# A change to a kernel

A Trainium2 kernel in raw Bass. Each change is traced through the code before it is run; then its result is given, and at the end why.

## The inputs

From the reference program:

~~~python
D_MODEL = 1024
BATCH = 1
SEQ = 1024
DEPTH = 2
N_MIXERS = 2
EXPAND = 2
D_INNER = EXPAND * D_MODEL
HEAD_SIZE = 64
N_HEADS = D_INNER // HEAD_SIZE
LORA_DECAY = 64
LORA_A = 64
LORA_V = 32
N_LERP = 6
CONV_WIDTH = 3
N_RWKV = (DEPTH + 1) // 2
N_CONV = DEPTH // 2
RMS_EPS = 1e-6
GN_EPS = 64e-5
L2_EPS = 1e-12
DEPTH_2 = 1
D_MIX = D_MODEL
ATT_HEADS = 8
ATT_HEAD_DIM = 64
ATT_WIDTH = ATT_HEADS * ATT_HEAD_DIM
KV_LATENT = 128
IDX_HEADS = 8
IDX_DIM = 32
TOPK_MAX = 256
Q_BLOCK = 128
SSM_WIDTH = D_MIX - ATT_WIDTH
GROUP_CH = 16
N_GROUPS = SSM_WIDTH // GROUP_CH
STATE = 64
DT_MIN = 0.001
DT_MAX = 0.1
LN_EPS = 1e-5
DEEPNORM_ALPHA = (2 * DEPTH_2) ** 0.25
DEEPNORM_BETA = (8 * DEPTH_2) ** -0.25
SPLITS = (ATT_WIDTH, KV_LATENT, IDX_HEADS * IDX_DIM, IDX_DIM, IDX_HEADS, ATT_WIDTH, SSM_WIDTH, SSM_WIDTH)
D_IN = sum(SPLITS)
_drawn_inputs = setup_inputs
def setup_inputs(seed=0):
    out = dict(first_inputs(seed))
    for name, value in second_inputs(seed + 1).items():
        if name != "x":
            out[name + "_2"] = value
    return out
def setup_inputs(seed=0):
    import zlib
    import numpy as np
    out = dict(_drawn_inputs(seed))
    spreads = {}
    factors = {'a_w1': 4.399,
     'a_w2': 4.371,
     'a_lnw': 4.951,
     'a_lnb': 4.961,
     'b_norm': 2.926,
     'final_norm': 2.872,
     'kv_norm_g_2': 8.0,
     'w_uk_2': 3.329,
     'w_uv_2': 2.762,
     'log_dt_2': 64.0,
     'a_re_2': 64.0,
     'a_im_2': 64.0,
     'b_re_2': 64.0,
     'b_im_2': 64.0,
     'c_re_2': 64.0,
     'c_im_2': 64.0,
     'b_glu_2': 64.0,
     'ln_b_2': 5.699}
    for name, (base, spread) in spreads.items():
        noise = np.random.default_rng([zlib.crc32(name.encode()), seed]).standard_normal(out[name].shape)
        drawn = base * np.exp(spread * noise) if base else spread * noise
        out[name] = __import__('jax').numpy.asarray(drawn.astype(out[name].dtype))
    for name, factor in factors.items():
        out[name] = (out[name] * factor).astype(out[name].dtype)
    return out
~~~

## The kernel

This version passes the check below. Parts that the changes do not touch are left out, as marked.

~~~python
import math
from contextlib import ExitStack
import concourse.bass as bass
from concourse import mybir
F32 = mybir.dt.float32
F32R = mybir.dt.float32r
ACT = mybir.ActivationFunctionType
ALU = mybir.AluOpType
P = 128
SEQ = 1024
D = 1024
DI = 2048
ND = D // P
NF = DI // P
HEAD = 64
HALF = 512
NHALF = SEQ // HALF
CH = 64
NCH = 4
PASS = NCH * CH
NPASS = HALF // PASS
CONV = 3
# ... lines 23 to 36 left out
def build_constants(nc, sb, block, s, scratch, base):
    k = dict(base)
    per_head = ("diag", "center", "upper_incl", "upper", "neg16u", "neg16l", "neg32l", "neg64l")
    k.update((n, sb("const_" + n, [P, CH], F32)) for n in per_head)
# ... lines 41 to 44 left out
    def _(pool):
# ... lines 46 to 50 left out
        def select(t, compare, base, pattern, mult, fill, blocks=None):
            v = t[:, :] if blocks is None else t[:, :].rearrange("p (a b) -> p a b", b=blocks)
            step(nc.gpsimd.affine_select(out=v, in_=v, compare_op=compare, fill=fill, base=base,
                                         pattern=pattern, channel_multiplier=mult))
        step(nc.gpsimd.memset(k["ident"][:, :], 0.0))
        select(k["ident"], ALU.not_equal, 0, [[-1, P]], 1, 1.0)
# ... lines 57 to 62 left out
        def by_head(name, src):
            for hd in range(2):
                r = slice(hd * HEAD, (hd + 1) * HEAD)
                step(nc.gpsimd.tensor_copy(k[name][r, :], src[r, r]))
        by_head("diag", k["ident"])
        work = k["work"]
        step(nc.gpsimd.tensor_scalar(work[:, :], k["b64"][:, :], -1.0 / HEAD, 0.0, ALU.mult, ALU.add))
        step(nc.gpsimd.tensor_tensor(work[:, :], k["ident"][:, :], work[:, :], ALU.add))
# ... lines 71 to 89 left out
        nc.gpsimd.memset(k["chunk_keep"][:, 0:PASS:CH], 0.0).then_inc(s["const"], 1)
    return k
def rwkv_block(nc, d, x1t, base):
    with ExitStack() as ctx:
# ... lines 94 to 96 left out
        bank = [ctx.enter_context(nc.psum_tensor(f"a_bank{i}", [P, HALF], F32)) for i in range(8)]
# ... lines 98 to 112 left out
        w_rows, a_rows = slice(0, LORA), slice(LORA, 2 * LORA)
        t = {n: sb("t_" + n, [P, PASS]) for n in ("sg", "Ls", "eN", "eLp", "as", "ksq", "kk", "k2", "y", "ysq", "var", "yn")}
        pair = [{n: sb(f"p{i}_{n}", [P, PASS]) for n in ("eL", "v", "bon", "gs")} for i in range(2)]
        for i in range(2):
            pair[i].update((n, sb(f"p{i}_{n}", [P, NCH, CH])) for n in "BK")
            pair[i]["AR"] = sb(f"p{i}_AR", [P, NCH, 2, CH])
            pair[i]["pc"] = sb(f"p{i}_pc", [P, NVEC])
        trs = sb("trs", [P, 4, NCH, CH])
        tr = {n: trs[:, i, :, :] for i, n in enumerate("ABVK")}
        xtok = sb("xtok", [P, PASS // P, D])
        sc = {n: sb("sc_" + n, [P, NCH, CH]) for n in ("Arb", "Aak", "Ark", "M32", "M64")}
        iv1, iv2, pr12 = (sb(n, [P, 2, NCH, CH]) for n in ("iv_1", "iv_2", "pr_12"))
        iv = {"S1": iv1[:, 0, :, :], "E1": iv1[:, 1, :, :], "S2": iv2[:, 0, :, :], "E2": iv2[:, 1, :, :], "X": sb("iv_X", [P, NCH, CH])}
        iv["Z"], iv["Y"] = iv["S1"], iv["E1"]
        pr = {n: sb("pr_" + n, [P, NCH, CH]) for n in ("W0", "G", "H")}
        pr["P1"], pr["P2"] = pr12[:, 0, :, :], pr12[:, 1, :, :]
        col4 = {n: sb("c4_" + n, [P, NCH]) for n in ("sum", "var", "rstd", "ss", "rinv")}
        dg = sb("dg", [P, NCH, CH])
        ln = sb("ln", [P, 2])
        S4 = sb("S4", [P, NCH + 1, CH])
        S_all = sb("S_all", [P, NF, CH])
# ... lines 134 to 146 left out
        with nc.Block() as block:
            k = build_constants(nc, sb, block, s, [ends[:, 1, i * P:(i + 1) * P] for i in range(4)], base)
            @block.sync
            def _(sp):
                for i, n in enumerate(VEC):
                    src = d[n][0] if n != "a_rk" else d[n][0].rearrange("h n -> (h n)")
                    sp.dma_start(rows1[i * NF:(i + 1) * NF, :], src.rearrange("(r c) -> r c", c=P)).then_inc(s["rows"], 16)
                sp.dma_start(rows2[0:ND, :], d["a_norm"][0].rearrange("(r c) -> r c", c=P)).then_inc(s["rows"], 16)
                sp.dma_start(rows2[ND:7 * ND, :], d["a_mu"][0].rearrange("j (r c) -> (j r) c", c=P)).then_inc(s["rows"], 16)
                sp.dma_start(lwa1[:, :, w_rows], d["a_w1"][0].rearrange("(k q) n -> q k n", q=P)).then_inc(s["lora1"], 16)
                sp.dma_start(lwa1[:, :, a_rows], d["a_a1"][0].rearrange("(k q) n -> q k n", q=P)).then_inc(s["lora1"], 16)
            @block.tensor
            def _(pe):
                pe.wait_ge(s["rows"], 16 * (len(VEC) + 2))
                pe.wait_ge(s["const"], 1)
                nv, nd = len(VEC) * NF, 7 * ND
                nc.tensor.transpose(bank[0][:, 0:nv], rows1[0:nv, :], k["ident"][0:nv, 0:nv]).then_inc(s["pg"], 1)
                nc.tensor.transpose(bank[1][:, 0:nd], rows2[0:nd, :], k["ident"][0:nd, 0:nd]).then_inc(s["pout"], 2)
            @block.vector
            def _(v):
                first = [("x1t0", 16), ("x1t1", 16), ("osb", 2), ("bd", 1), ("gs", 1), ("Yout", 1), ("dve_pass", 1), ("tail", 2), ("Sc", 1), ("py", 1), ("prs", 1), ("var", 1)]
                first = [(s[name], count) for name, count in first]
# ... lines 169 to 174 stand in the diff
                nc.vector.memset(S4[:, 2, :], 0.0).then_inc(s["bv"], 1)
                nc.vector.memset(S4[:, 3, :], 0.0).then_inc(s["xT"], 1)
                nc.vector.memset(S4[:, 4, :], 0.0).then_inc(s["bdR"], 1)
                nc.vector.memset(hlast[:, :], 0.0).then_inc(s["hl"], 1)
                v.wait_ge(s["pout"], 2)
                nc.vector.tensor_copy(dcols[:, :, :].rearrange("p a b -> p (a b)"), bank[1][:, 0:7 * ND])
                nc.vector.tensor_copy(pcols[:, 0:7, :].rearrange("p a b -> p (a b)"), bank[0][:, 0:7 * NF]).then_inc(s["pcols"], 1)
                v.wait_ge(s["pcols"], 1)
                v.wait_ge(s["lora1"], 32)
                for cols, j in ((w_rows, 1), (a_rows, 4)):
                    nc.vector.tensor_tensor(lwa1m[:, :, cols], lwa1[:, :, cols], dcols[:, 1 + j, :].unsqueeze(2).to_broadcast([P, ND, LORA]), ALU.mult)
                nc.vector.tensor_scalar(pcols[:, HW0, :], pcols[:, W0, :], 0.5, None, ALU.mult)
                nc.vector.tensor_scalar(pcols[:, HA0, :], pcols[:, A0, :], 0.5, None, ALU.mult)
                nc.vector.tensor_scalar(pcols[:, OMKA, :], pcols[:, KA, :], -1.0, 1.0, ALU.mult, ALU.add).then_inc(s["pcols"], 1)
            @block.scalar
            def _(act):
# ... lines 191 to 196 stand in the diff
                with eng.Fori(0, NPASS) as q:
                    ps = h * NPASS + q
                    before(ps, h)
                    first(ps * NF, 0, 0, ps)
                    step(ps * NF, 0, 0, q, ps * NF + 1)
                    with eng.Fori(0, NF // 2 - 1) as kk:
                        for i in range(2):
                            n = ps * NF + kk * 2 + (i + 1)
                            step(n, 1 - i, kk * 2 + (i + 1), q, n + 1, kk * 2 + i)
                    step(ps * NF + (NF - 1), 1, NF - 1, q, None, NF - 2)
                after(h)
        with nc.Block() as block:
            @block.sync
            def _(sp):
                def weights(m, p):
                    sp.wait_ge(s["prk"], m + 1)
                    sp.wait_ge(s["lwa2_zero"], 1)
                    sp.dma_start(lwa2[w_rows, 0, :], d["a_w2"][0][:, bass.ds(p * P, P)]).then_inc(s["wk"], 16)
                    sp.dma_start(lwa2[a_rows, 1, :], d["a_a2"][0][:, bass.ds(p * P, P)]).then_inc(s["wk"], 16)
                    sp.dma_start(wt[:, 1, :, :], w_in[1][:, :, bass.ds(p * P, P)]).then_inc(s["wk"], 16)
                    sp.dma_start(wt[:, 0, :, :], w_in[0][:, :, bass.ds(p * P, P)]).then_inc(s["wr"], 16)
# ... lines 218 to 238 left out
            def _(pe):
                mm, ident = nc.tensor.matmul, k["ident"]
                def before(ps, h):
# ... lines 242 to 244 left out
                    for c in range(ND):
                        for b in range(PASS // P):
                            m = nc.tensor.transpose(bank[c][:, b * P:(b + 1) * P], xtok[:, b, c * P:(c + 1) * P], ident[:, :])
                        m.then_inc(s["xT"], 1)
                    for c in range(ND):
                        pe.wait_ge(s["sq"], ps * ND + c + 1)
                        mm(bank[0][:, 0:PASS], k["ones"][:, :], sqt[c % 2][:, :], start=(c == 0), stop=(c == ND - 1)).then_inc(s["sq_used"], 1)
                    m = ps * NF
                    pe.wait_ge(s["wk"], (m + 1) * 48)
                    for c in range(ND):
                        pe.wait_ge(s["xx"], ps * ND + c + 1)
                        h_c, first, last = hT[:, c, 1:PASS + 1], c == 0, c == ND - 1
                        mm(bank[3][:, 0:PASS], lwa1[:, c, :], h_c, start=first, stop=False)
                        mm(bank[3][:, 0:PASS], lwa1m[:, c, :], xx[c % 2][:, :], start=False, stop=last).then_inc(s["lwa_used"], 1)
# ... lines 259 to 264 left out
                def columns_of(o, src, col):
                    for c in range(NCH):
                        for rows in HEADS:
                            r = mm(o[rows, c:c + 1], src[rows, c * CH:(c + 1) * CH], col[rows, 0:1], start=True, stop=True)
                    return r
                def rows_of(o, col):
                    for c in range(NCH):
                        for rows in HEADS:
                            r = mm(o[rows, c * CH:(c + 1) * CH], col[rows, c:c + 1].to_broadcast([HEAD, CH]), ident[rows, rows], start=True, stop=True)
                    return r
                def by_head(o, lhs, src):
                    for rows in HEADS:
                        r = mm(o[rows, :], lhs[rows, 0:HEAD], src[rows, :], start=True, stop=True)
                    return r
                def low_rank(m):
                    pe.wait_ge(s["wk"], (m + 1) * 48)
                    pe.wait_ge(s["bdR"], m + 1)
                    mm(bank[0][:, 0:PASS], lwa2[:, 0, :], hwa[:, :], start=True, stop=True)
                    mm(bank[0][:, PASS:], lwa2[:, 1, :], hwa[:, :], start=True, stop=True).then_inc(s["pwa"], 1)
                def project(o, j, src, lo, hi):
                    for c in range(lo, hi):
                        r = mm(o, wt[:, j, c, :], src[:, c, :], start=(c == 0), stop=(c == ND - 1))
# ... lines 287 to 305 left out
                def vals(m, lo, hi, bk=1):
                    if lo == 0:
                        pe.wait_ge(s["wv"], (m + 1) * 16)
                        if bk == 1:
                            pe.wait_ge(s["k2"], m + 1)
                    r = project(bank[bk][:, 0:PASS], 2, lerp["v"], lo, hi)
# ... lines 312 to 328 left out
                def normed(n):
# ... lines 330 to 333 left out
                    for c in range(NCH):
                        for rows in HEADS:
                            r = mm(bank[6][rows, c * CH:(c + 1) * CH], t["y"][rows, c * CH:(c + 1) * CH], dg[rows, c, :], start=True, stop=True)
                    r.then_inc(s["prs"], 1)
                def first(m, par, p, ps):
                    low_rank(m)
                    pe.wait_ge(s["xg"], ps * ND + ND)
                    gate(m, 0, ND)
                    receptance(m, 0, ND)
                    key_norm(m)
                    bonus_sum(m, pair[par])
                    key_norm_out(m)
                def step(n, par, p, q, m, p_before=None):
                    bdt, e2 = pair[par], pair[1 - par]
                    ready = pe.compute_val(n + 1)
                    def quad(bk, lhs, rhs, wide=CH, at=0):
                        for c in range(NCH):
                            for rows in HEADS:
                                r = mm(bank[bk][rows, at + c * wide:at + (c + 1) * wide], lhs[rows, c, :], rhs[rows, c, :], start=True, stop=True)
                        return r
                    def turn(bk, src, at=0, by=k["diag"]):
                        for c in range(NCH):
# ... lines 356 to 361 stand in the diff
                    A, R = bdt["AR"][:, :, 0, :], bdt["AR"][:, :, 1, :]
                    V = bdt["v"][:, :].rearrange("p (c n) -> p c n", n=CH)
                    AR = bdt["AR"][:, :, :, :].rearrange("p c w t -> p c (w t)")
                    two = pe.compute_val(n + 2)
                    at_tiles()
                    pe.wait_ge(s["bd"], two)
                    quad(3, bdt["B"], AR, 2 * CH).then_inc(s["N"], 1)
                    quad(4, A, bdt["B"]).then_inc(s["Mm"], 1)
                    two = pe.compute_val(n + 2)
                    at_tiles()
                    pe.wait_ge(s["bonus_out"], two)
                    quad(5, bdt["K"], AR, 2 * CH).then_inc(s["Aak"], 1)
                    chained = pe.compute_val(n * NCH + 1)
                    at_tiles()
                    pe.wait_ge(s["Sc"], chained)
                    pe.wait_ge(s["vcp"], ready)
                    turn(7, A)
                    turn(7, bdt["B"], PASS).then_inc(s["trAB"], 1)
                    if m is not None:
                        low_rank(m)
                        pe.wait_ge(s["vcp"], n + 1)
                    fill(keys, 0, 2)
# ... lines 384 to 422 stand in the diff
                        key_norm(m)
# ... lines 424 to 435 stand in the diff
                    if m is not None:
                        key_norm_out(m)
                        at_tiles()
                        pe.wait_ge(s["Ark_out"], ready)
                        bonus_sum(m, e2)
# ... lines 441 to 451 stand in the diff
                    fill(vals, 2, 5)
                    def heads(bk, at, c, lhs, rhs, start, stop):
                        for rows in HEADS:
                            r = mm(bank[bk][rows, at + c * CH:at + (c + 1) * CH], lhs[rows, c, :], rhs[rows, c, :], start=start, stop=stop)
                        return r
                    at_tiles()
                    pe.wait_ge(s["P12"], ready)
                    quad(3, pr["P1"], tr["B"]).then_inc(s["pG"], 1)
                    if m is not None:
                        unit = pe.compute_val(m + 2)
                        at_tiles()
                        pe.wait_ge(s["bd"], unit)
                        pe.wait_ge(s["bonus_out"], unit)
                    for c in range(NCH):
                        heads(6, 0, c, tr["K"], tr["V"], True, False)
                        h = heads(6, 0, c, tr["B"], pr["P2"], False, True)
                    h.then_inc(s["pH"], 1)
                    if m is None:
                        at_tiles()
                        pe.wait_ge(s["Ark_out"], ready)
                    quad(5, pr["P1"], sc["Arb"]).then_inc(s["pR"], 1)
# ... lines 473 to 479 left out
                    for c in range(NCH):
                        if c:
                            states = pe.compute_val(n * NCH + c + 1)
# ... lines 483 to 485 left out
                        heads(2, 0, c, sc["Ark"], tr["V"], True, False)
                        heads(2, 0, c, sc["Arb"], pr["P2"], False, False)
# ... lines 488 to 494 left out
                def after(h):
                    with pe.Fori(0, ND // 2) as j:
                        for i in range(2):
# ... lines 498 to 501 left out
                            for c in range(NF):
                                mm(bank[i][:, :], wo[i][:, c, :], yT[:, c, :], start=(c == 0), stop=False)
                            pe.wait_ge(s["resid"], n + 3)
                            for b in range(HALF // P):
                                r = mm(bank[i][:, b * P:(b + 1) * P], resid[i][:, b * P:(b + 1) * P], ident[:, :], start=False, stop=(b == HALF // P - 1))
# ... lines 507 to 509 left out
            def _(act):
# ... lines 511 to 541 left out
                def vals(m, e, bk=1):
                    act.wait_ge(s["pv"], m + 2)
                    act.wait_ge(s["bv"], m + 1)
                    a(e["v"][:, :], bank[bk][:, 0:PASS], ACT.Copy).then_inc(s["vcp"], 1)
# ... lines 546 to 560 left out
                def step(n, par, p, q, m, p_before=None):
                    e = pair[1 - par]
                    def copy(tile, bk, done, scale=1.0):
                        return a(tile[:, :, :].rearrange("p a b -> p (a b)"), bank[bk][:, 0:PASS], ACT.Copy, scale=scale).then_inc(s[done], 1)
                    def copy_two(tiles, bk, done, scale=1.0):
                        return a(tiles[:, :, :, :].rearrange("p w a b -> p (w a b)"), bank[bk][:, :], ACT.Copy, scale=scale).then_inc(s[done], 1)
                    ready = n + 1
                    act.wait_ge(s["trAB"], ready)
                    copy_two(trs[:, 0:2, :, :], 7, "trAB_out")
                    if m is not None:
                        rates(m, e)
                    act.wait_ge(s["pE2"], ready)
                    copy_two(iv2, 2, "S2E2")
                    act.wait_ge(s["pE4"], ready)
                    act.wait_ge(s["X1"], ready)
                    copy_two(iv1, 7, "S4E4")
                    if m is not None:
                        decays(m, e)
                    act.wait_ge(s["pE8"], ready)
                    copy(iv["E2"], 2, "E8")
                    if m is not None:
                        keys(m, e)
                    act.wait_ge(s["pZY"], 2 * n + 1)
                    copy_two(iv1, 4, "ZY")
                    act.wait_ge(s["trVK"], ready)
                    copy_two(trs[:, 2:4, :, :], 7, "trVK_out")
                    act.wait_ge(s["pZY"], 2 * n + 2)
                    copy_two(iv1, 4, "ZY")
                    act.wait_ge(s["pW0"], ready)
                    copy(pr["W0"], 7, "W0c")
                    if m is not None:
                        bonus(m, e)
                        gate(m, e)
                    act.wait_ge(s["pP12"], ready)
                    copy_two(pr12, 4, "P12", scale=-1.0)
                    if m is not None:
                        vals(m, e)
                    act.wait_ge(s["py"], n + 2)
                    act.wait_ge(s["prs"], n + 1)
                    act.wait_ge(s["var"], n + 1)
                    for c in range(NCH):
                        cols = slice(c * CH, (c + 1) * CH)
                        o = a(t["ysq"][:, cols], bank[2][:, cols], ACT.Square, accum_out=col4["sum"][:, c:c + 1])
                    o.then_inc(s["ysq"], 1)
                    a(t["y"][:, :], bank[2][:, 0:PASS], ACT.Copy).then_inc(s["Yout"], 1)
                def after(h):
                    with act.Fori(0, ND // 2) as j:
                        for i in range(2):
                            n = h * ND + j * 2 + i
                            act.wait_ge(s["dve_pass"], (h + 1) * NPASS + 1)
                            act.wait_ge(s["xres"], 16 * h + 16)
                            act.wait_ge(s["pout"], n + 1)
                            a(resid[i].rearrange("p (b n) -> p b n", n=P), xres[:, :, bass.ds((j * 2 + i) * P, P)], ACT.Copy).then_inc(s["resid"], 1)
# ... lines 614 to 621 left out
            def _(pool):
# ... lines 623 to 639 left out
                def root(n):
                    pool.wait_ge(s["var"], n + 2)
                    nc.gpsimd.tensor_tensor(col4["rstd"][:, :], col4["var"][:, :], k["minus_half"][:, :].to_broadcast([P, NCH]), ALU.pow).then_inc(s["rstd"], 1)
# ... lines 643 to 651 left out
            def _(v):
# ... lines 653 to 693 left out
                def side_by_side(e, w, in0, in1):
                    return tt(e["AR"][:, :, w, :], in0[:, :].rearrange("p (c n) -> p c n", n=CH), in1[:, :].rearrange("p (c n) -> p c n", n=CH), ALU.mult)
# ... lines 696 to 710 left out
                def clamp(m):
                    v.wait_ge(s["pss"], m + 1)
                    ts(col4["ss"][:, :], bank[6][:, 0:NCH], L2_EPS * L2_EPS, None, ALU.max).then_inc(s["ssm"], 1)
# ... lines 714 to 733 left out
                def step(n, par, p, q, m, p_before=None):
                    ready = n + 1
                    e, e2 = pair[par], pair[1 - par]
                    def spread(n):
                        v.wait_ge(s["ysq"], n + 1)
                        ts(col4["var"][:, :], col4["sum"][:, :], 1.0 / HEAD, GN_EPS, ALU.mult, ALU.add).then_inc(s["var"], 1)
                    def scales(n):
                        v.wait_ge(s["rstd"], n + 1)
                        v.wait_ge(s["prs"], n + 1)
                        tt(dg[:, :, :], same("diag"), col4["rstd"][:, :].unsqueeze(2).to_broadcast([P, NCH, CH]), ALU.mult).then_inc(s["diag"], 1)
# ... lines 744 to 755 left out
                    def four(bk):
                        return bank[bk][:, 0:PASS].rearrange("p (c n) -> p c n", n=CH)
                    def same(mask):
                        return k[mask][:, :].unsqueeze(1).to_broadcast([P, NCH, CH])
                    def masked(tile, bk, mask):
                        return tt(tile[:, :, :], four(bk), same(mask), ALU.mult)
                    def add_to_x(after, psum_ready, x_ready):
                        v.wait_ge(s[psum_ready], ready)
                        v.wait_ge(s[x_ready], ready)
                        x = iv["X"][:, :, :].rearrange("p a b -> p (a b)")
                        tt(x, bank[3][:, 0:PASS], x, ALU.add).then_inc(s[after], 1)
                    def masked_heads(tile, bk, w, mask):
                        src = bank[bk][:, :].rearrange("p (c w t) -> p c w t", c=NCH, w=2)
                        return tt(tile[:, :, :], src[:, :, w, :], same(mask), ALU.mult)
                    v.wait_ge(s["N"], ready)
                    masked_heads(iv["S1"], 3, 0, "neg16u").then_inc(s["S1"], 1)
                    v.wait_ge(s["Mm"], ready)
                    masked(iv["E1"], 4, "neg16l").then_inc(s["S1E1"], 1)
                    if p_before is not None:
                        spread(n - 1)
                    v.wait_ge(s["S1"], ready)
                    tt(iv["X"][:, :, :], iv["S1"][:, :, :], same("diag"), ALU.add).then_inc(s["X1"], 1)
                    masked_heads(sc["Arb"], 3, 1, "upper_incl").then_inc(s["Arb_out"], 1)
                    masked(sc["M32"], 4, "neg32l")
                    masked(sc["M64"], 4, "neg64l").then_inc(s["M64"], 1)
                    v.wait_ge(s["Aak"], ready)
                    masked_heads(sc["Aak"], 5, 0, "upper")
                    masked_heads(sc["Ark"], 5, 1, "upper_incl").then_inc(s["Ark_out"], 1)
                    if p_before is not None:
                        scales(n - 1)
                    if m is not None:
                        columns(m, e2, p + 1)
                    add_to_x("X2", "pX2", "X1")
                    if m is not None:
                        rates(m, e2)
                    add_to_x("X4", "pX4", "X2")
                    if p_before is not None:
                        tail(n - 1, e2, p_before)
                    add_to_x("X8", "pX8", "X4")
                    if m is not None:
                        keys(m, e2)
                        bonus_keys(m, e2)
                    v.wait_ge(s["Sc"], n * NCH + 1)
                    v.wait_ge(s["py"], n + 1)
                    ts(S4[:, 0, :], S_all[:, bass.ds(p, 1), :].rearrange("p o n -> p (o n)"), 1.0, None, ALU.mult).then_inc(s["Sload"], 1)
# ... lines 801 to 807 stand in the diff
                    def ends():
                        return e["eL"][:, CH - 1:PASS:CH].unsqueeze(2).to_broadcast([P, NCH, CH])
                    v.wait_ge(s["pG"], ready)
                    v.wait_ge(s["Sload"], ready)
                    tt(pr["G"][:, :, :], same("diag"), four(3), ALU.add).then_inc(s["G"], 1)
                    v.wait_ge(s["pH"], ready)
                    tt(pr["H"][:, :, :], four(6), ends(), ALU.mult).then_inc(s["H"], 1)
                    v.wait_ge(s["pR"], ready)
                    tt(e["AR"][:, :, 1, :], e["AR"][:, :, 1, :], four(5), ALU.add).then_inc(s["R"], 1)
                    v.wait_ge(s["H"], ready)
                    for c in range(NCH):
                        v.wait_ge(s["pS"], n * NCH + c + 1)
                        stt(S4[:, c + 1, :], bank[7][:, c * CH:(c + 1) * CH], e["eL"][:, (c + 1) * CH - 1:(c + 1) * CH], pr["H"][:, c, :], ALU.mult, ALU.add).then_inc(s["Sc"], 1)
                    v.wait_ge(s["Sc"], (n + 1) * NCH + 1)
                    ts(S_all[:, bass.ds(p, 1), :].rearrange("p o n -> p (o n)"), S4[:, NCH, :], 1.0, None, ALU.mult).then_inc(s["Ssave"], 1)
                    if m is None:
                        spread(n)
                        scales(n)
                        tail(n, e, p)
                        v.wait_ge(s["tail"], n + 3)
                        nc.vector.memset(t["sg"][:, 0:1], 0.0).then_inc(s["dve_pass"], 1)
                def after(h):
# ... lines 830 to 837 left out
def conv_block(nc, d, x1t, xT, base):
    with ExitStack() as ctx:
# ... lines 840 to 842 left out
        bank = [ctx.enter_context(nc.psum_tensor(f"b_bank{i}", [P, HALF], F32)) for i in range(6)]
        wide = ctx.enter_context(nc.psum_tensor("b_wide", [P, SEQ], F32))
# ... lines 845 to 856 left out
        rows = sb("rows", [P, P])
        cols = sb("cols", [P, 2 * ND + CONV * NF])
        taps = cols[:, 2 * ND:2 * ND + CONV * NF].rearrange("p (j f) -> p j f", f=NF)
# ... lines 860 to 864 left out
        def tokens(h):
            return slice(h * HALF, (h + 1) * HALF)
# ... lines 867 to 870 left out
        def low(eng, l, x, rounded):
# ... lines 872 to 893 left out
        with nc.Block() as block:
            @block.sync
            def _(sp):
                for i, v in enumerate((d["b_norm"][0], d["final_norm"])):
                    sp.dma_start(rows[i * ND:(i + 1) * ND, :], v.rearrange("(r c) -> r c", c=P)).then_inc(s["rows"], 16)
                sp.dma_start(rows[2 * ND:nrow, :], d["b_conv"][0].rearrange("j (r c) -> (j r) c", c=P)).then_inc(s["rows"], 16)
# ... lines 900 to 914 left out
            def _(pe):
                pe.wait_ge(s["rows"], 48)
                nc.tensor.transpose(bank[0][:, 0:nrow], rows[0:nrow, :], base["ident"][0:nrow, 0:nrow]).then_inc(s["cols"], 1)
                for i in range(4):
                    nc.tensor.transpose(bank[4][:, 0:nrow], rows[0:nrow, :], base["ident"][0:nrow, 0:nrow]).then_inc(s[f"p{i}"], 1)
                nc.tensor.transpose(bank[4][:, 0:nrow], rows[0:nrow, :], base["ident"][0:nrow, 0:nrow]).then_inc(s["pout"], 2)
# ... lines 921 to 994 left out
            def _(pool):
                for h in range(NHALF):
                    with pool.Fori(0, NF) as f:
# ... lines 998 to 1000 left out
                        low(nc.gpsimd, yL_f, y[:, :], yR_f).then_inc(s["yL"], 1)
            @block.vector
            def _(v):
                tt, ts, stt = nc.vector.tensor_tensor, nc.vector.tensor_scalar, nc.vector.scalar_tensor_tensor
                v.wait_ge(s["cols"], 1)
                nc.vector.tensor_copy(cols[:, :], bank[0][:, 0:nrow]).then_inc(s["out1"], 1)
# ... lines 1007 to 1012 left out
                def normed(h, c):
# ... lines 1014 to 1016 left out
                    stt(ht[c % 2][:, :], xT[:, c, tokens(h)], cols[:, c:c + 1], rs[:, tokens(h)], ALU.mult, ALU.mult).then_inc(s["ht"], 1)
                def low_h(h, c):
                    v.wait_ge(s["hR"], h * ND + c + 1)
                    low(nc.vector, hL[:, c, :], ht[c % 2][:, :], hR[:, c, :]).then_inc(s["hL"], 1)
                def low_weights(h, f, i):
                    v.wait_ge(s[f"wR{i}"], f + (h * NF + 1))
                    low(nc.vector, wL[:, i, :, :], w[:, i, :, :], wR[:, i, :, :]).then_inc(s[f"wL{i}"], 1)
                def chunk(h, f, more):
                    n = f + h * NF
                    pos = bass.ds(f, 1) if more else slice(f, f + 1)
# ... lines 1027 to 1058 left out
                def low_out(h, j, i):
                    v.wait_ge(s["woR"], h * ND + j * 2 + i + 1)
                    low(nc.vector, woL[i], wo[i], woR[i]).then_inc(s["woL"], 1)
# ... lines 1062 to 1085 left out
                for c in range(ND):
                    m = stt(xT[:, c, :], xT[:, c, :], cols[:, ND + c:ND + c + 1], rs[:, :], ALU.mult, ALU.mult)
# ... lines 1088 to 1096 left out
IH, IDIM = 8, 32
# ... lines 1098 to 1116 left out
def s5_block(nc, d, xT, base, mixed, latent, gate_a):
    w_in = d["w_in_2"][0].rearrange("(k q) n -> q k n", q=P)
    with ExitStack() as outer:
        y2 = outer.enter_context(nc.sbuf_tensor("s_y2", [P, SUB, SSM], F32))
        with ExitStack() as ctx:
# ... lines 1122 to 1138 left out
            wide = sub.enter_context(nc.psum_tensor("s_wide", [P, 2 * HALF], F32))
# ... lines 1140 to 1149 left out
            with nc.Block() as block:
# ... lines 1151 to 1171 left out
                def _(pe):
# ... lines 1173 to 1180 left out
                    for i, t in enumerate((ca, cb)):
                        for b in range(4):
                            m = nc.tensor.transpose(bank[2 + i][:, b * P:(b + 1) * P], t[:, b, :], base["ident"][:, :])
                        m.then_inc(s["cT"], 1)
                    pe.wait_ge(s["ldd"], 16)
                    nc.tensor.transpose(bank[4][0:GCH, 0:GRP], dr[:, :], base["ident"][0:GRP, 0:GRP]).then_inc(s["dT"], 1)
                    pe.wait_ge(s["pw"], 1)
                    for i in range(NK):
                        m = nc.tensor.transpose(wide[:, i * GRP:(i + 1) * GRP], pw[:, i, :], base["ident"][0:GRP, 0:GRP])
# ... lines 1190 to 1203 left out
                def _(v):
# ... lines 1205 to 1250 left out
                    ch(tt(dd[:, :, :], dg[:, :].unsqueeze(2).to_broadcast([GCH, GRP, GCH]), base["ident"][0:GCH, 0:GCH].unsqueeze(1).to_broadcast([GCH, GRP, GCH]), ALU.mult))
# ... lines 1252 to 1282 left out
            with nc.Block() as block:
# ... lines 1284 to 1293 left out
                def _(pe):
                    def project(gb, i, lo, hi):
# ... lines 1296 to 1298 left out
                        for n in range(lo, hi):
                            c, hf = divmod(n, NHALF)
                            t = slice(hf * HALF, (hf + 1) * HALF)
# ... lines 1302 to 1306 left out
                    with pe.Fori(0, GRP // GB) as gb:
# ... lines 1308 to 1310 left out
                        for g in range(GB):
                            m = nc.tensor.transpose(turned[:, g * P:(g + 1) * P], u4[:, g, :, :].rearrange("p i c -> p (i c)"), base["ident"][:, :])
                        m.then_inc(s["usT"], 1)
                        pe.wait_ge(s["stb"], gb + 1)
                        for g in range(GB):
                            m = nc.tensor.transpose(turned_b[:, g * P:(g + 1) * P], stb[:, g, :, :].rearrange("p i c -> p (i c)"), base["ident"][:, :])
# ... lines 1317 to 1343 left out
                def _(act):
                    with act.Fori(0, GRP // GB) as gb:
# ... lines 1346 to 1356 left out
                        for l in range(LEVELS):
# ... lines 1358 to 1361 left out
                            for g in range(GB):
                                m = nc.scalar.activation(rt[l % 2][:, g, :], base["ident"][:, :], ACT.Copy, scale=a4[:, kr, g:g + 1])
# ... lines 1364 to 1416 left out
        with ExitStack() as ctx:
# ... lines 1418 to 1421 left out
            NE = SSM // P
# ... lines 1423 to 1425 left out
            rows = sb("rows", [2 * NE, P])
# ... lines 1427 to 1431 left out
            with nc.Block() as block:
                @block.sync
                def _(sp):
                    sp.dma_start(rows[:, :], d["b_glu_2"][0].rearrange("(r c) -> r c", c=P)).then_inc(s["rows"], 16)
# ... lines 1436 to 1438 left out
                def _(pe):
                    def gate(e, steps):
                        for n in steps:
                            k, hf = divmod(n, NHALF)
                            t = slice(hf * HALF, (hf + 1) * HALF)
# ... lines 1444 to 1446 left out
                    pe.wait_ge(s["rows"], 16)
                    nc.tensor.transpose(bank[3][:, 0:2 * NE], rows[:, :], base["ident"][0:2 * NE, 0:2 * NE]).then_inc(s["bT"], 1)
                    for j in range(SUB):
# ... lines 1450 to 1452 left out
                        for e in range(NE):
                            m = nc.tensor.transpose(bank[j % 2][:, e * P:(e + 1) * P], y2[:, j, e * P:(e + 1) * P], base["ident"][:, :])
# ... lines 1455 to 1463 left out
                    for e in range(NE):
                        for i, (w, rhs, nk, o) in enumerate(((wg, yT, NE, 0), (wg, yT, NE, SSM))):
                            if e:
                                pe.wait_ge(s[("val", "out1")[i]], e)
                            for k in range(nk):
                                for hf in range(NHALF):
                                    t = slice(hf * HALF, (hf + 1) * HALF)
# ... lines 1471 to 1523 left out
def attention_block(nc, d, xT, base, mixed, latent, gaT):
    with ExitStack() as ctx:
# ... lines 1526 to 1539 left out
        with ExitStack() as sub:
# ... lines 1541 to 1548 left out
            with nc.Block() as block:
# ... lines 1550 to 1558 left out
                def _(pe):
                    for b in range(NB):
                        m = nc.tensor.transpose(big[1][:, b * P:(b + 1) * P], latent[:, 3, b * P:(b + 1) * P], base["ident"][:, :])
                    m.then_inc(s["pwi"], 1)
                    pe.wait_ge(s["wuk"], 16)
                    for h in range(AH // 2):
                        m = nc.tensor.transpose(po[1][:, h * P:(h + 1) * P], wuk[:, 2 * h:2 * h + 2, :].rearrange("p a b -> p (a b)"), base["ident"][:, :])
                    m.then_inc(s["pwuk"], 1)
                    pe.wait_ge(s["csq"], 1)
                    for hf in range(NHALF):
                        t = slice(hf * HALF, (hf + 1) * HALF)
# ... lines 1570 to 1573 left out
                    for h in range(AH):
                        r = slice((h % 2) * AD, (h % 2 + 1) * AD)
                        if h >= 2:
                            pe.wait_ge(s["ql"], h - 1)
                        for hf in range(NHALF):
                            t = slice(hf * HALF, (hf + 1) * HALF)
# ... lines 1580 to 1582 left out
                    for b in range(NB):
                        m = nc.tensor.transpose(tp[:, b * P:(b + 1) * P], cT[:, b * P:(b + 1) * P], base["ident"][:, :])
# ... lines 1585 to 1619 left out
        with ExitStack() as sub:
# ... lines 1621 to 1637 left out
            def pieces(n):
                return [slice(a, min(a + HALF, n)) for a in range(0, n, HALF)]
            with nc.Block() as block:
                @block.tensor
                def _(pe):
                    def scores(k):
# ... lines 1644 to 1648 left out
                        m.then_inc(s["sc"], 1)
                    def index(k):
                        b, h = divmod(k, IH)
                        pe.wait_ge(s["pT"], k + 1)
                        rows = slice((h % 4) * IDIM, (h % 4 + 1) * IDIM)
                        for t in pieces(keys(b + B0)):
                            m = nc.tensor.matmul(tp[:, t], qiT[rows, h // 4, (b + B0) * P:(b + B0 + 1) * P], kiT[rows, t], start=True, stop=True)
                        m.then_inc(s["logit"], 1)
                    def turn(k):
                        pe.wait_ge(s["exp"], k + 1)
                        if k:
                            pe.wait_ge(s["pT"], k)
                            pe.wait_ge(s["rl"], min(k, ISLOTS))
                        for j in range(k // AH + 1):
                            m = nc.tensor.transpose(tp[:, j * P:(j + 1) * P], sm[k % 2][:, j * P:(j + 1) * P], base["ident"][:, :])
                        m.then_inc(s["tr"], 1)
# ... lines 1665 to 1679 left out
                    def turn_heads(b):
                        pe.wait_ge(s["att"], (b + 1) * AH)
                        for j in range(NQ):
                            m = nc.tensor.transpose(po[1][:, j * P:(j + 1) * P], att[:, j * P:(j + 1) * P], base["ident"][:, :])
# ... lines 1684 to 1686 left out
                    for k in range(SLOTS):
                        b, h = divmod(k, AH)
                        turn(k)
# ... lines 1690 to 1740 left out
                def _(pool):
# ... lines 1742 to 1752 left out
                    for b in range(NB):
# ... lines 1754 to 1758 left out
                        tb = slice(b * P, (b + 1) * P)
# ... lines 1760 to 1769 left out
                def _(v):
                    tt, ts, stt = nc.vector.tensor_tensor, nc.vector.tensor_scalar, nc.vector.scalar_tensor_tensor
                    ch = Chain(v, s["v"])
                    def softmax(k):
# ... lines 1774 to 1777 left out
                        v.wait_ge(s["sc"], k + 1)
# ... lines 1779 to 1786 left out
                    def choose(b, h):
                        sc = score[b % 2][:, 0:keys(b)]
# ... lines 1789 to 1791 left out
                        for i in range((h - 1) * steps // parts, h * steps // parts):
                            ch(nc.vector.max(top[:, :], sc))
                            ch(nc.vector.match_replace(sc, top[:, :], sc, LEAST))
                        if h == parts:
                            ts(mb[b % 2][:, 0:keys(b)], sc, LEAST, MASKED, ALU.not_equal, ALU.mult).then_inc(s["chosen"], 1)
# ... lines 1797 to 1820 left out
def output_block(nc, d, xT, base, mixed, out):
    with ExitStack() as ctx:
# ... lines 1823 to 1825 left out
        bank = [ctx.enter_context(nc.psum_tensor(f"o_bank{i}", [P, D], F32)) for i in range(2)]
# ... lines 1827 to 1832 left out
        with nc.Block() as block:
# ... lines 1834 to 1845 left out
            def _(pe):
                pe.wait_ge(s["ai"], 1)
                for b in range(NB):
                    tb = slice(b * P, (b + 1) * P)
                    if b >= 2:
                        pe.wait_ge(s["r"], b - 1)
                    for hf in range(2):
                        t = slice(hf * HALF, (hf + 1) * HALF)
# ... lines 1854 to 1874 left out
            def _(v):
                tt, ts, stt = nc.vector.tensor_tensor, nc.vector.tensor_scalar, nc.vector.scalar_tensor_tensor
                ts(ai[:, :], base["ident"][:, :], ALPHA, None, ALU.mult).then_inc(s["ai"], 1)
# ... lines 1878 to 1891 left out
def rwkv_conv_hybrid_program(nc, d, out):
    x1t = nc.dram_tensor("x1t", (D, SEQ), F32, kind="Internal").ap()
    with ExitStack() as ctx:
        base = {n: ctx.enter_context(nc.sbuf_tensor("base_" + n, [P, P], F32)) for n in ("ident", "ones")}
# ... lines 1896 to 1922 left out
~~~

## The check

Each version is built for the chip and then run in the instruction-level simulator with its race detector on. The run must end, and the outputs must be finite and agree with the reference within bounds. A version can fail by a data race, a semaphore race, a deadlock, NaN or inf, wrong values, a read of memory that it has not written, or a refusal by the build. The simulator fills memory that was never written with NaN and refuses most reads of bytes that still belong to an earlier tile. The race detector takes semaphore waits and drains, with what follows from them, as order. Queue order serves between TensorE's matmuls and transposes, except in the row-tile case below; on another engine it does not order a compute instruction's write after an earlier compute instruction's read, whatever the distance. It also counts as data races, when nothing orders them, two engines on one PSUM bank and 32-partition quadrant, reads included; two matmuls from different row tiles of one tiling mode into one bank and quadrant; and two Pool instructions in which different Q7 cores both read or both write the same 16 partitions, the cores being counted from each operand's start partition. A wait on an engine's compute instruction covers its earlier compute instructions. Most reads of SBUF or PSUM bytes last written under another tensor's name are refused, padding included.

## Change 1, to the kernel above

~~~diff
--- before.py
+++ after.py
@@ -169,6 +169,8 @@
                 for i, (sem, count) in enumerate(first):
                     nc.vector.memset(iv["X"][:, 0, i:i + 1], 0.0).then_inc(sem, count)
                 nc.vector.memset(S_all[:, :, :], 0.0)
+                for i in (2, 4):
+                    nc.vector.memset(bank[i][:, :], 0.0)
                 nc.vector.memset(lwa2[:, :, :], 0.0).then_inc(s["lwa2_zero"], 1)
                 nc.vector.memset(S4[:, 0, :], 0.0).then_inc(s["prk"], 1)
                 nc.vector.memset(S4[:, 1, :], 0.0).then_inc(s["pv"], 1)
@@ -191,6 +193,7 @@
                 act.wait_ge(s["const"], 1)
                 nc.scalar.activation(t["y"][:, 0:1], k["ident"][:, 0:1], ACT.Copy).then_inc(s["bonus_out"], 1)
                 nc.scalar.activation(t["ysq"][:, 0:1], k["ident"][:, 0:1], ACT.Copy).then_inc(s["resid"], 2)
+        BLOCKS = [(slice(g * 32, (g + 1) * 32), slice(g % 2 * 32, g % 2 * 32 + 32)) for g in range(4)]
         HEADS = [slice(i * HEAD, (i + 1) * HEAD) for i in range(2)]
         def loops(eng, before, first, step, after):
             with eng.Fori(0, NHALF) as h:
@@ -356,6 +359,29 @@
                             for rows in HEADS:
                                 r = mm(bank[bk][rows, at + c * CH:at + (c + 1) * CH], src[rows, c, :], by[rows, :], start=True, stop=True)
                         return r
+                    def blocks(bk, lhs, rhs, at=0):
+                        for c in range(NCH):
+                            for rows, cols in BLOCKS:
+                                r = mm(bank[bk][rows, at + c * CH:at + (c + 1) * CH][:, cols], lhs[rows, c, cols], rhs[rows, c, cols], start=True, stop=True)
+                        return r
+                    def turn_blocks(bk, src, at=0):
+                        for c in range(NCH):
+                            for rows, cols in BLOCKS:
+                                r = mm(bank[bk][rows, at + c * CH:at + (c + 1) * CH][:, cols], src[rows, c, cols], ident[rows, rows], start=True, stop=True)
+                        return r
+                    def corner(bk, lhs, rhs, inner):
+                        for c in range(NCH):
+                            for hd in range(2):
+                                up, low = (slice(hd * HEAD + i * 32, hd * HEAD + (i + 1) * 32) for i in range(2))
+                                src, left = (low, slice(0, 32)) if inner else (up, slice(0, 32))
+                                r = mm(bank[bk][up, c * CH + 32:(c + 1) * CH], lhs[src, c, left], rhs[src, c, 32:CH], start=True, stop=True)
+                        return r
+                    def turn_upper(bk, src, at):
+                        for c in range(NCH):
+                            for hd in range(2):
+                                up = slice(hd * HEAD, hd * HEAD + 32)
+                                r = mm(bank[bk][up, at + c * CH:at + c * CH + 32], src[up, c, 0:32], ident[up, up], start=True, stop=True)
+                        return r
                     def fill(what, lo, hi):
                         if m is not None:
                             what(m, lo, hi)
@@ -384,39 +410,39 @@
                     at_tiles()
                     pe.wait_ge(s["S1E1"], ready)
                     pe.wait_ge(s["Yout"], ready)
-                    quad(2, iv["E1"], iv["S1"])
-                    quad(2, iv["S1"], iv["E1"], at=PASS).then_inc(s["pE2"], 1)
+                    blocks(2, iv["E1"], iv["S1"])
+                    blocks(2, iv["S1"], iv["E1"], at=PASS).then_inc(s["pE2"], 1)
                     fill(keys, 2, 6)
                     at_tiles()
                     pe.wait_ge(s["S2E2"], ready)
                     pe.wait_ge(s["Arb_out"], ready)
-                    quad(3, iv["E2"], iv["X"]).then_inc(s["pX2"], 1)
+                    blocks(3, iv["E2"], iv["X"]).then_inc(s["pX2"], 1)
                     at_tiles()
                     pe.wait_ge(s["trAB_out"], ready)
-                    quad(7, iv["E2"], iv["S2"])
-                    quad(7, iv["S2"], iv["E2"], at=PASS).then_inc(s["pE4"], 1)
+                    blocks(7, iv["E2"], iv["S2"])
+                    blocks(7, iv["S2"], iv["E2"], at=PASS).then_inc(s["pE4"], 1)
                     if p_before is not None:
                         normed(n - 1)
                     fill(keys, 6, ND)
                     fill(receptance, 0, 2)
                     at_tiles()
                     pe.wait_ge(s["S4E4"], ready)
-                    quad(2, iv["S1"], iv["E1"]).then_inc(s["pE8"], 1)
+                    blocks(2, iv["S1"], iv["E1"]).then_inc(s["pE8"], 1)
                     at_tiles()
                     pe.wait_ge(s["X2"], ready)
-                    quad(3, iv["E1"], iv["X"]).then_inc(s["pX4"], 1)
+                    blocks(3, iv["E1"], iv["X"]).then_inc(s["pX4"], 1)
                     fill(receptance, 2, 6)
                     at_tiles()
                     pe.wait_ge(s["E8"], ready)
                     pe.wait_ge(s["X4"], ready)
-                    quad(3, iv["E2"], iv["X"]).then_inc(s["pX8"], 1)
+                    blocks(3, iv["E2"], iv["X"]).then_inc(s["pX8"], 1)
                     fill(receptance, 6, ND)
                     fill(gate, 0, 2)
                     at_tiles()
                     pe.wait_ge(s["X8"], ready)
                     pe.wait_ge(s["M64"], ready)
-                    quad(4, sc["M32"], iv["X"])
-                    turn(4, iv["X"], PASS).then_inc(s["pZY"], 1)
+                    blocks(4, sc["M32"], iv["X"])
+                    turn_blocks(4, iv["X"], PASS).then_inc(s["pZY"], 1)
                     turn(7, V, by=k["center"])
                     turn(7, bdt["K"], PASS).then_inc(s["trVK"], 1)
                     if m is not None:
@@ -424,12 +450,12 @@
                     merged = pe.compute_val(2 * n + 1)
                     at_tiles()
                     pe.wait_ge(s["ZY"], merged)
-                    quad(3, iv["Y"], iv["Z"]).then_inc(s["pX32"], 1)
+                    blocks(3, iv["Y"], iv["Z"]).then_inc(s["pX32"], 1)
                     fill(gate, 2, 6)
                     at_tiles()
                     pe.wait_ge(s["X32"], ready)
-                    quad(4, sc["M64"], iv["X"])
-                    turn(4, iv["X"], PASS).then_inc(s["pZY"], 1)
+                    corner(4, sc["M64"], iv["X"], True)
+                    turn_upper(4, iv["X"], PASS).then_inc(s["pZY"], 1)
                     at_tiles()
                     pe.wait_ge(s["trVK_out"], ready)
                     quad(7, sc["Aak"], tr["V"]).then_inc(s["pW0"], 1)
@@ -441,11 +467,12 @@
                     merged = pe.compute_val(2 * n + 2)
                     at_tiles()
                     pe.wait_ge(s["ZY"], merged)
-                    quad(3, iv["Y"], iv["Z"]).then_inc(s["pTT"], 1)
+                    corner(3, iv["Y"], iv["Z"], False).then_inc(s["pTT"], 1)
                     fill(gate, 6, ND)
                     fill(vals, 0, 2)
                     at_tiles()
                     pe.wait_ge(s["TT"], ready)
+                    pe.wait_ge(s["X_zero"], ready)
                     pe.wait_ge(s["W0c"], ready)
                     quad(4, iv["X"], tr["A"])
                     quad(4, iv["X"], pr["W0"], at=PASS).then_inc(s["pP12"], 1)
@@ -801,7 +828,16 @@
                     if m is not None:
                         clamp(m)
                     add_to_x("X32", "pX32", "X8")
-                    add_to_x("TT", "pTT", "X32")
+                    v.wait_ge(s["X32"], ready)
+                    for hd in range(2):
+                        low = slice(hd * HEAD + 32, (hd + 1) * HEAD)
+                        o = nc.vector.memset(iv["X"][low, :, 0:32], 0.0)
+                    o.then_inc(s["X_zero"], 1)
+                    v.wait_ge(s["pTT"], ready)
+                    for hd in range(2):
+                        up = slice(hd * HEAD, hd * HEAD + 32)
+                        o = nc.vector.tensor_copy(iv["X"][up, :, 32:CH], four(3)[up, :, 32:CH])
+                    o.then_inc(s["TT"], 1)
                     if m is not None:
                         unit_keys(m, e2)
                         gate(m, e2)
~~~

### Trace

1. The hunks, in order.
- H1: VectorE memsets PSUM `bank[2]` and `bank[4]` ([128, 512] fp32) in the first block.
- H2: `BLOCKS` = (rows 0:32, cols 0:32), (32:64, 32:64), (64:96, 0:32), (96:128, 32:64).
- H3: new helpers `blocks`, `turn_blocks`, `corner`, `turn_upper`, all K = M = N = 32.
- H4: `quad`/`turn` into banks 2, 3, 7, 4 become `blocks`/`turn_blocks`; waits unchanged.
- H5: `pX32` by `blocks(3)`; second `pZY` by `corner(4, ..., True)` and `turn_upper`.
- H6: `pTT` by `corner(3, ..., False)`; new wait `s["X_zero"]`.
- H7: VectorE replaces `add_to_x("TT", ...)` by two memsets (`X_zero`) and two copies (`TT`).

2. H1. Legal? VectorE writes fp32 to PSUM, a 4-byte dtype. In the first block the printed TensorE lines touch only banks 0 and 1. The memsets precede `memset(lwa2...).then_inc(s["lwa2_zero"], 1)` and the `prk`, `pv`, `bv`, `xT`, `bdR` increments, and a wait on one covers earlier VectorE work. `before` first writes bank 2 and bank 4 in the next block; its waits, lines 242 to 244, are left out. No printed line races here.

3. Semaphore `X_zero`. The definition of `s` is left out, so whether the name needs declaring cannot be read. Counts: one increment per step, on the last memset. Step n = 0 gives 1 against `ready` = 1; n = 31 gives 32; the last, n = 2·2·16 − 1 = 63, gives 64. `TT` still gets one increment per step. The counts agree.

4. Tile legality. In `blocks`, both operands start at partition 32g and the output starts at 32g. The Trainium skill, "TensorE: Matmul & The Clock Gate", says the row position follows the operand start, the column position follows the output start, and 0/32/64/96 are allowed. Tile (96, 96) is inside that. `corner` uses tiles (32, 0), (96, 64) when `inner`, else (0, 0), (64, 64). Each output is 32 fp32 columns in one bank.

5. Row tiles within one call. `blocks(2, ...)`: row tile g writes quadrant g only, so four row tiles meet four quadrants of bank 2. The second call, `at=PASS`, repeats the same pairing. `turn_blocks(4)` after `blocks(4)` also keeps row tile g on quadrant g. None of these pairs share a quadrant across row tiles.

6. Row tiles in H5. The two new lines are adjacent:
`corner(4, sc["M64"], iv["X"], True)`
`turn_upper(4, iv["X"], PASS).then_inc(s["pZY"], 1)`
- `corner`, hd = 0: `src = low` = 32:64, output `up` = 0:32. Row tile 32 writes bank 4, quadrant 0, columns 32:64 (c = 0), 96:128, 160:192, 224:256 (c = 3).
- `corner`, hd = 1: row tile 96 writes bank 4, quadrant 2.
- `turn_upper`, hd = 0: operands `src[up, c, 0:32]` and `ident[up, up]` at 0:32. Row tile 0 writes bank 4, quadrant 0, columns 256:288 up to 448:480.
- `turn_upper`, hd = 1: row tile 64 writes quadrant 2.

Both are 32×32 matmuls, one tiling mode. Is anything between them? `corner` carries no `then_inc`, and no `wait_ge`, `at_tiles()` or drain stands between the lines. Do disjoint columns help? The Trainium skill, "PSUM — Partial Sum Buffer", says different row tiles cannot access one bank at once, software must synchronise them, and two such writes to one bank and quadrant collide. The check exempts row tiles from queue order. Row tiles 32 and 0 on bank 4, quadrant 0, are therefore an unordered pair at n = 0, and so are row tiles 96 and 64 on quadrant 2.

7. The earlier 32-tile writes to bank 4. `blocks(4)`/`turn_blocks(4)` (row tile 0, quadrant 0) precede `corner(4)` (row tile 32). `pZY` reaches 1, ScalarE runs `copy_two(iv1, 4, "ZY")`, and TensorE passes `pe.wait_ge(s["ZY"], merged)` with merged = 1. That chain orders them. After `turn_upper`, `quad(4, iv["X"], ...)` follows the wait on `ZY` ≥ 2. Bank 3: `corner(3, ..., False)` uses row tile 0 on quadrant 0 and row tile 64 on quadrant 2, as `blocks(3)` does, and follows the wait on `X32`.

8. Unwritten parts of PSUM read by whole-bank copies.
- Bank 2: `before` transposes write columns 0:256 of all 8 banks. Columns 256:512 lose their full writer `quad(2, at=PASS)`; H1 covers them before `copy_two(iv2, 2)`.
- Bank 4: columns 256:512 are read by `copy_two(iv1, 4)` after `turn_blocks`; H1 covers the off-diagonal blocks.
- Bank 7: `turn(7, A)` and `turn(7, B, PASS)` fill 0:512 before `blocks(7)`.
- Bank 3: `quad(3, bdt["B"], AR, 2 * CH)` fills 0:512 each step.

No read meets unwritten bytes.

9. Values. Off-diagonal blocks of `iv2`, `iv1` and `iv["X"]` now hold stale finite data. Do they enter a product? `blocks` and `turn_blocks` read only `[rows, c, cols]` diagonal blocks. `corner(4)` reads `M64[low, 0:32]` and `X[low, 32:64]`, the latter diagonal, and yields Z[up, 32:64]. `corner(3)` reads `Y[up, 0:32]`, written by `turn_upper`, and `Z[up, 32:64]`. Before `quad(4, iv["X"], ...)` reads all of X, the lower-left is zeroed and the upper-right is overwritten. The old add placed the corner onto a zero block, so the copy gives the same value. Every new matmul has `start=True`; the Trainium skill, "PSUM — Partial Sum Buffer", says this clears bits and leaves data, so neighbouring columns survive.

10. H7 ordering.
- Memsets after VectorE's own `add_to_x("X32")`: closed by `v.wait_ge(s["X32"], ready)`.
- Memset of `X[low, :, 0:32]` against TensorE: earlier reads precede `pX32`, which VectorE waited on. `corner(4)` reads `X[low, c, 32:64]` and `turn_upper` reads `X[up, c, 0:32]`, both other bytes.
- Copies read bank 3 after `v.wait_ge(s["pTT"], ready)`; source and destination start in the same quadrant, 0 or 2.
- The removed call took waits on `pTT` and `X32`; both reappear.
- The next step's `tt(iv["X"], ...)` follows the `pG` wait, which comes after `pP12`.

No cycle arises: `X_zero` depends only on `X32`, which precedes the TensorE wait.

11. Weighing. Steps 2, 4, 5 and 7 to 10 close on printed lines, and values agree. Step 3 leaves the declaration of `X_zero` unseen, so no verdict rests on it. Step 6 holds on every schedule, in the first step, n = 0: `corner(4, ..., True)` and `turn_upper(4, ...)` write bank 4, quadrants 0 and 2, from different row tiles with no wait between them. The forecast is a data race reported as a PSUM bank conflict.

Verdict before the run: it fails with a data race (chance of passing: 10 in 100).

### Result

The version failed with a data race.

~~~text
PsumBankConflict: PSUM bank conflict (core 0): PE WRITE(a_bank4) and the earlier PE WRITE(a_bank4) both use PSUM bank 4, partitions 0-31, and nothing orders them: the earlier instruction is PE instruction #365 and engine PE is only synchronized with PE instructions through #354. PSUM collision: two Tensor Engine matmuls from different row tiles (stationary operands at SBUF partitions 32 and 0, tiling mode 32x32) write the same PSUM bank quadrant (partitions 0-31 and 0-31) without ordering. The PE array runs different row tiles of one tiling mode concurrently; on trn2 this is NRT error 1004 (PSUM_COLLISION) at 4 or more fp32 columns per matmul and silently wrong sums at 1-2 columns.
Prior Instruction I-845 :  PE Matmult out=[dt.float32@a_bank4_set+224:[[512, 32], [1, 32]]] in=[dt.float32@a_iv_X_set+8416:[[256, 32], [1, 32]], dt.float32@a_sc_M64_set+8384:[[256, 32], [1, 32]]] start_tensor_calc=True stop_tensor_calc=True tile_size=(32, 32) tile_position=(32, 0) 
Current Instruction I-847 :  PE Matmult out=[dt.float32@a_bank4_set+256:[[512, 32], [1, 32]]] in=[dt.float32@base_ident_set:[[128, 32], [1, 32]], dt.float32@a_iv_X_set:[[256, 32], [1, 32]]] start_tensor_calc=True stop_tensor_calc=True tile_size=(32, 32) tile_position=(0, 0) 
~~~

## Trying a fix

Step 6 found it. PE instruction I-845 is the last hd = 0 matmul of `corner(4, sc["M64"], iv["X"], True)`, row tile 32, at +224; I-847 is the first of `turn_upper`, row tile 0, at +256. Both use bank 4, partitions 0-31; PE synchronisation ends at #354.

~~~diff
--- before.py
+++ after.py
@@ -456,8 +456,10 @@
                     pe.wait_ge(s["X32"], ready)
                     corner(4, sc["M64"], iv["X"], True)
-                    turn_upper(4, iv["X"], PASS).then_inc(s["pZY"], 1)
                     at_tiles()
                     pe.wait_ge(s["trVK_out"], ready)
                     quad(7, sc["Aak"], tr["V"]).then_inc(s["pW0"], 1)
+                    at_tiles()
+                    pe.wait_ge(s["W0c"], ready)
+                    turn_upper(4, iv["X"], PASS).then_inc(s["pZY"], 1)
                     if m is not None:
                         key_norm_out(m)
@@ -612,8 +614,8 @@
                     act.wait_ge(s["trVK"], ready)
                     copy_two(trs[:, 2:4, :, :], 7, "trVK_out")
+                    act.wait_ge(s["pW0"], ready)
+                    copy(pr["W0"], 7, "W0c")
                     act.wait_ge(s["pZY"], 2 * n + 2)
                     copy_two(iv1, 4, "ZY")
-                    act.wait_ge(s["pW0"], ready)
-                    copy(pr["W0"], 7, "W0c")
                     if m is not None:
                         bonus(m, e)
~~~

ScalarE's `pW0` wait covers `corner`, and TensorE's `W0c` wait then orders `turn_upper` after it on quadrants 0 and 2. ScalarE must copy W0 before the second ZY, or the two engines would deadlock. Each step still gives one `W0c` and two `pZY` increments, and needs no new semaphore. The remaining risk is a later fault which the stop at n = 0 hid, or the unseen body of `at_tiles`. Chance of passing: 82 in 100.

The patched version passed the check.

The run bears out that the `W0c` wait orders the two row tiles, and the check found no later fault; the patched version was not run on a chip. The patch cures the fault but adds more order than needed: `turn_upper` and the second ZY copy now also follow `quad(7, ...)` and the W0 copy. It gives up that overlap and no part of the change. A TensorE wait on a semaphore that `corner` alone increments should do; that was not run. The later `W0c` wait is now redundant.

## Why change 1 failed

The rule that decides the case stands in the message and in the Trainium skill, "PSUM — Partial Sum Buffer": different row tiles of one tiling mode must not write one bank and quadrant unsynchronised. The replaced `quad` and `turn` kept each head's operands and output on the same `rows`, so a quadrant had one row tile.

A chip would be harmed: message and page both give error 1004 at 4 or more fp32 columns, and these matmuls write 32.

The trace in hindsight. Step 6 decided it. Its second pair, row tiles 96 and 64 on quadrant 2, is not reported, since the message names one pair; the same `W0c` wait in the patched version orders it too.

Steps 2 and 3 rested on left-out lines. The result settles step 3: the build accepted `s["X_zero"]`. The patched version keeps the memsets of banks 2 and 4, the `blocks` calls and the VectorE corner code, which supports steps 2, 4, 5 and 10 in the simulator only.

To carry over. When matmuls are cut into 32x32 tiles, list for each run of TensorE matmuls with no wait that covers the earlier ones the operand start partition, output bank and output quadrant. Two different operand starts of one tiling mode on one bank and quadrant need a semaphore wait or drain that covers the earlier matmul, or separate banks or quadrants, or one operand start, even at disjoint columns.
